# A change to a kernel

A Trainium2 kernel in raw Bass. Each change is traced through the code before it is run; then its result is given, and at the end why.

## The inputs

From the reference program:

~~~python
D_MODEL = 1024
BATCH = 1
SEQ = 1024
DEPTH = 1
GRID_W = 64
CTX_LEN = 256
N_MIXERS = 3
HY_ORDER = 2
HY_FILTER_WIDTH = 64
HY_EMB_DIM = 33
HY_INNER_MLPS = 2
HY_DECAY_TARGET = 1e-2
HY_SHORT_DECAY_PCT = 0.3
HY_LONG_DECAY_PCT = 1.5
RW_HEAD_DIM = 64
RW_HEADS = D_MODEL // RW_HEAD_DIM
RW_DECAY_LORA = max(32, int(round(1.8 * D_MODEL ** 0.5 / 32)) * 32)
RW_A_LORA = max(32, int(round(1.8 * D_MODEL ** 0.5 / 32)) * 32)
RW_GATE_LORA = max(32, int(round(0.6 * D_MODEL ** 0.8 / 32)) * 32)
RW_GN_EPS = 64e-5
FN_GROUPS = 8
FN_GROUP_DIM = D_MODEL // FN_GROUPS
N_EXPERTS = 16
EC_CAPACITY = 2
D_FF_EXPERT = 2 * D_MODEL
LN_EPS = 1e-5
ADALN_EPS = 1e-6
DEEPNORM_ALPHA = (2 * DEPTH) ** 0.25
DEEPNORM_BETA = (8 * DEPTH) ** -0.25
F32 = jnp.float32
CHUNK = 64
CONV_W = 5
POOL_WINDOWS = (2, 4, 8, 16)
POOL_DIM = D_MODEL // 4
POOL_GROUP = POOL_DIM // len(POOL_WINDOWS)
SSD_DIM = 3 * D_MODEL // 8
SSD_HEAD_DIM = 64
SSD_HEADS = SSD_DIM // SSD_HEAD_DIM
SSD_GROUPS = 2
def setup_inputs(seed=0):
    out = dict(first_inputs(seed))
    for name, value in second_inputs(seed + 1).items():
        if name != "x":
            out[name + "_2"] = value
    return out
def setup_inputs(seed=0):
    import zlib
    import numpy as np
    out = dict(_drawn_inputs(seed))
    spreads = {}
    factors = {'hy_b_in': 2.868,
     'hy_conv_b': 3.181,
     'hy_f_freq': 8.0,
     'hy_b_out': 3.708,
     'ctx_2': 4.204,
     'c_ctx_2': 6.07,
     'norm1_g_2': 3.027,
     'norm2_g_2': 5.609,
     'pool_scale_2': 7.371,
     'ssd_conv_b_2': 8.0,
     'ssd_d_2': 200.0,
     'ssd_norm_g_2': 5.367,
     'gdn_norm_g_2': 8.0}
    for name, (base, spread) in spreads.items():
        noise = np.random.default_rng([zlib.crc32(name.encode()), seed]).standard_normal(out[name].shape)
        drawn = base * np.exp(spread * noise) if base else spread * noise
        out[name] = __import__('jax').numpy.asarray(drawn.astype(out[name].dtype))
    for name, factor in factors.items():
        out[name] = (out[name] * factor).astype(out[name].dtype)
    return out
~~~

## The kernel

This version passes the check below. Parts that the changes do not touch are left out, as marked.

~~~python
import math
from collections import namedtuple
from contextlib import ExitStack
import concourse.bass as bass
import numpy as np
from concourse import mybir
F32 = mybir.dt.float32
U32 = mybir.dt.uint32
ALU = mybir.AluOpType
ACT = mybir.ActivationFunctionType
AX_X = mybir.AxisListType.X
ds = bass.ds
P = 128
D = 1024
KT = D // P
T = 1024
TT = T // P
BANK = 512
HALF = T // BANK
GRID_W = 64
ROWS = T // GRID_W
CTX = 256
# ... lines 23 to 30 left out
KINDS = 3
Q = 256
NQ = D // Q
# ... lines 34 to 40 left out
EW = 512
# ... lines 42 to 45 left out
COLS = {}
def _place_columns():
    at = 0
# ... lines 49 to 52 left out
        COLS[name] = (at, n)
# ... lines 54 to 59 left out
def signals(nc, stage, names, pool_dma=""):
    sems = {n: nc.alloc_semaphore(f"{stage}_{n}") for n in names.split()}
    OPEN_SIGNALS.extend(sems.values())
    sems.update({n: nc.alloc_semaphore(f"{stage}_{n}") for n in pool_dma.split()})
    return namedtuple("Signals", sems)(*sems.values())
# ... lines 65 to 70 left out
class Steps:
    def __init__(self, engine, sem):
        self.engine, self.sem, self.base, self.n = engine, sem, 0, 0
    def did(self, instruction):
        instruction.then_inc(self.sem, 1)
        self.n += 1
        return self.n
    def wait(self, n=None):
        self.engine.wait_ge(self.sem, self.base + (self.n if n is None else n))
    def link(self, instruction):
        self.did(instruction)
        self.wait()
MV_COLS = 4 * BANK
MV_SLOT_K = 2
MV_SLOTS = KT // MV_SLOT_K
MV_GROUPS = 6
MOD_GROUPS = 3
ROW_BANK, COL_BANK = 6, 7
ADA_AT = 64
LATE_ROW_BANK, LATE_COL_BANK, LATE_COL_AT = 1, 0, 256
GROUPS_IN, GROUPS_LATE = (1, 2, 5), (3, 4)
def mod_columns(m, group):
    return m.ps[:, COL_BANK, 16 * group:16 * group + 16].rearrange("p (j b) -> p b j", b=4)
def ada_columns(m, group, bank=COL_BANK, at=ADA_AT):
    return m.ps[:, bank, at + 32 * group:at + 32 * group + 32].rearrange("p (j b c) -> p b j c", b=4, c=2)
def mod_weights(m, group, kp):
    name, first = ("mod_w", group) if group < MOD_GROUPS else ("ada_w", group - MOD_GROUPS)
    return m.dram[name][:, kp * MV_SLOT_K:(kp + 1) * MV_SLOT_K, first * MV_COLS:(first + 1) * MV_COLS]
def matvec(nc, m, lhs, k, w, bank=ROW_BANK):
    for j in range(4):
        last = nc.tensor.matmul(m.ps[32 * j:32 * j + 32, bank, :], lhs[:, k, :], w[:, j * BANK:(j + 1) * BANK],
                                start=(k == 0), stop=(k == KT - 1))
    return last
def rows_to_columns(nc, m, rows, group, bank=COL_BANK, at=ADA_AT):
# ... lines 105 to 110 left out
        last = nc.tensor.matmul(out, rows[:, b * P:(b + 1) * P], rhs, start=True, stop=True)
    return last
def load_input_chunk(sp, m, kind, c):
    at = kind * D + c * BANK
    sp.dma_start(m.w_in[:, c], m.dram["hy_w_in"][:, :, at:at + BANK]).then_inc((m.ahead.w0, m.ahead.w1)[c], 16)
def filter_weights(m):
    early = m.dft[:].rearrange("p n u f -> p (n u f)")
    return early[:, 4 * TT * Q:4 * TT * Q + 4 * Q].rearrange("p (s d c) -> p s d c", s=2, d=2)
def load_filter(sp, m, j):
# ... lines 120 to 127 stand in the diff
    ready = (s.w0, s.w1, s.w2, s.w3)
    x_in = (s.x0, s.x1, s.x2, s.x3, s.x4, s.x5, s.x6, s.x7)
    hT = m.hT
    dead = (hT[:].rearrange("p k t -> p (k t)"), m.dft[:].rearrange("p n u f -> p (n u f)"))
    slot_at = lambda j: dead[j // 2][:, (j % 2) * MV_SLOT_K * MV_COLS:(j % 2 + 1) * MV_SLOT_K * MV_COLS].rearrange("p (k n) -> p k n", n=MV_COLS)
# ... lines 133 to 149 left out
    ):
# ... lines 151 to 155 left out
        def _(sp):
            sp.dma_start(m.cols[:], m.dram["cols"]).then_inc(s.params, 16)
# ... lines 158 to 160 left out
            sp.dma_start(pos_cols[:], m.dram["pos"][:, 0, BANK:D]).then_inc(s.x0, 16)
            for t in range(TT):
                sp.dma_start(m.X[:, t, :], m.dram["x"][:, t, :]).then_inc(x_in[t], 16)
                sp.dma_start(pos_rows[:, t, :], m.dram["pos"][:, t, 0:BANK]).then_inc(x_in[t], 16)
            sp.dma_start(m.ident[:], m.dram["ident"]).then_inc(s.ident, 16)
            for slot in range(MV_SLOTS):
                sp.dma_start(slot_at(slot), m.dram["mod_w"][:, slot * MV_SLOT_K:(slot + 1) * MV_SLOT_K, 0:MV_COLS]
# ... lines 168 to 173 stand in the diff
        def _(act):
            act.wait_ge(s.params, 64)
            nc.scalar.activation(m.lhs_mod[:], m.cols[:, c_at:c_at + KT].unsqueeze(2).broadcast_to([P, KT, 32]), ACT.Silu
                                 ).then_inc(s.silu, 1)
            nc.scalar.activation(m.lhs_ada[:].rearrange("p k (r c) -> p k r c", c=2),
                                 m.cols[:, c2_at:c2_at + 2 * KT].rearrange("p (k c) -> p k c", c=2).unsqueeze(2)
                                 .broadcast_to([P, KT, 16, 2]), ACT.Silu)
            act.wait_ge(s.freq, 2)
            freq = m.cols[:, COLS["f_freq"][0]:COLS["f_freq"][0] + 1]
            for layer in range(3):
                act.wait_ge(s.mlp_mm, layer + 1)
                nc.scalar.activation(arg[:], mlp_ps, ACT.Identity, bias=fb[:, layer:layer + 1], scale=freq).then_inc(s.mlp_raw, 1)
# ... lines 186 to 198 left out
            for g in [*range(KT), *range(BY_ACT, 2 * KT)]:
                k, h = g % KT, g // KT
                act.wait_ge(s.hT_mm, g + 1)
                nc.scalar.activation(hT[:, k, h * BANK:(h + 1) * BANK], m.ps[:, g % T_BANKS, :], ACT.Identity,
                                     bias=m.mod[:, k:k + 1], scale=m.mod[:, KT + k:KT + k + 1]).then_inc(s.hT0, 1)
        @block.tensor
        def _(pe):
# ... lines 206 to 214 left out
            def turned(g):
                k, h = g % KT, g // KT
                if g == 0:
                    pe.wait_ge(s.ident, 16)
# ... lines 219 to 241 left out
        def _(v):
            st = Steps(v, s.vec)
            freq = m.cols[:, COLS["f_freq"][0]:COLS["f_freq"][0] + 1]
            nc.vector.memset(m.ones[:], 1.0).then_inc(s.vec, 1)
            st.n += 1
            v.wait_ge(s.params, 64)
            for at, name in ((0, "f_b1"), (1, "f_b2")):
                first, n = COLS[name]
                nc.vector.tensor_scalar(fb[:, at:at + n], m.cols[:, first:first + n], freq, None, ALU.mult).then_inc(s.freq, 1)
# ... lines 251 to 257 left out
            def arrive(t):
# ... lines 259 to 263 left out
                st.wait()
                st.did(nc.vector.bn_aggr(mv[:, t, :], mom[:, t, :, :].rearrange("p a b -> p (a b)")))
            def spread(h):
                st.wait()
# ... lines 268 to 291 left out
            for t in range(H, TT):
                nc.vector.tensor_scalar(m.X[:, t, :], m.X[:, t, :], mv[:, t, 0:1], rstd[:, t:t + 1], ALU.subtract, ALU.mult
                                        ).then_inc(s.xhat, 1)
            v.wait_ge(s.mod, 2)
            for g in range(KT, BY_ACT):
                k = g - KT
                v.wait_ge(s.hT_mm, g + 1)
# ... lines 299 to 310 stand in the diff
        nc.sbuf_tensor("h_larger", [P, TT, Q], F32) as hab,
# ... lines 312 to 400 stand in the diff
            def filter_pair(g):
                j, r = g // 4, g % 4
                pe.wait_ge(s.w3pq, 2 * j + 2)
                if g:
                    pe.wait_ge(s.gen_read, 2 * g)
                for a in range(2):
                    rows = slice(a * FW, (a + 1) * FW)
                    last = nc.tensor.matmul(m.ps[:, GEN_BANK + a, :], m.featT[rows, r::4],
                                            w3pq[rows].rearrange("p d c -> p (d c)"), start=True, stop=True)
                last.then_inc(s.gen_mm, 1)
            def norms(j):
                pe.wait_ge(s.sums, j + 1)
                if j:
                    pe.wait_ge(s.taps, j)
                nc.tensor.matmul(m.ps[0:1, COL_BANK, ROW_AT:ROW_AT + Q], m.ones[:, 0:1], hsum[:, j % 2, :], start=True, stop=True)
                for c in range(2):
                    at = NORM_AT + 2 * j + c
# ... lines 418 to 485 stand in the diff
                nc.vector.tensor_tensor(w3pq[:, 1, :], w3[:, j % 2, 0, :], w3[:, j % 2, 1, :], ALU.subtract).then_inc(s.w3pq, 1)
# ... lines 487 to 507 stand in the diff
            def direct(j, st):
                b = j % 2
                v.wait_ge(s.norm_mm, j + 1)
                v.wait_ge(bias_in[b], 16 * (j // 2 + 1))
                st.link(nc.vector.tensor_tensor(first[:, 1, :], m.ps[0:1, COL_BANK, ROW_AT:ROW_AT + Q], bias[:, b, :], ALU.mult))
                nc.vector.tensor_tensor(taps[0:1, b, 0, 0, :], taps[0:1, b, 0, 0, :], first[:, 1, :], ALU.add).then_inc(s.taps, 1)
            def scaled_taps(st):
                sums = m.ps[:, COL_BANK, NORM_AT:NORM_AT + 2 * KT].rearrange("p (o k) -> p o k", o=2)
                v.wait_ge(s.norm_mm, N_IT)
                st.link(nc.vector.tensor_scalar(vt[:, 3, :], sums[:, 0, :], float(T) * T, None, ALU.mult))
                st.link(nc.vector.tensor_tensor(vt[:, 3, :], sums[:, 1, :], vt[:, 3, :], ALU.mult))
                st.link(nc.vector.reciprocal(vt[:, 4, :], vt[:, 3, :]))
                last = (KINDS - 1) * KT
                for j in range(3):
# ... lines 522 to 565 stand in the diff
            st.did(nc.vector.tensor_tensor(m.mod[:, 16:N_MOD], m.ps[:, COL_BANK, 16:N_MOD], b, ALU.add))
            ada = m.ps[:, COL_BANK, ADA_AT + 64:ADA_AT + 2 * N_MOD].rearrange("p (n c) -> p c n", c=2)
            bias2 = m.cols[:, COLS["ada_b"][0] + 32:COLS["ada_b"][0] + N_MOD]
            for c in range(2):
                st.did(nc.vector.tensor_tensor(m.ada[:, c, 32:N_MOD], ada[:, c, :], bias2, ALU.add))
            st.wait()
# ... lines 572 to 574 left out
            part = m.ada[:, 0, 4 * KT:5 * KT]
            st.did(nc.vector.scalar_tensor_tensor(part, part, 1.0, g, ALU.add, ALU.mult))
def long_conv_stage(nc, m):
    s = signals(nc, "conv", "z0 z1 z2 taps1 mm copied k_free z_free y inv_mm inv_read vec tr_mm turned turned_odd", "stored")
    N_IT = 2 * NQ
# ... lines 580 to 584 left out
    with (
        nc.sbuf_tensor("k_sums", [P, U, 5, 2, Q], F32) as kc,
        nc.sbuf_tensor("class_pairs", [P, 4, 2, Q], F32) as s1,
# ... lines 588 to 590 left out
    ):
        half_of = lambda buffer, h: buffer[:, 4 * h:4 * h + 4, :].rearrange("p k n -> p (k n)")
        z, x, early_taps = m.conv_buffers
# ... lines 594 to 597 left out
        ahead = m.conv_ahead
# ... lines 599 to 611 left out
        def seq(slot):
            return m.dram["seq"][slot]
        @block.sync
        def _(sp):
            def load_taps(i):
                sp.dma_start(pq[i % 2], m.dram["taps"][i]).then_inc(taps_in[i % 2], 16)
            def load_z(i):
                sp.wait_ge(s.mm, z_unit(i - 1, 1) + 4)
                if i < NQ:
                    sp.wait_ge(m.seq_stored[i % 2], (NQ + i // 2 + 1) * 16)
# ... lines 622 to 644 left out
        def _(pe):
            def sums(n, half, u, terms):
# ... lines 647 to 683 left out
            def turn(g):
                q, par = g // 4, g % 2
                if q < NQ - 1:
                    pe.wait_ge(out_in[q], 16)
                else:
                    pe.wait_ge(s.inv_read, 4 * (N_IT - 1) + 2 * par + 2)
                if g < RING:
                    pe.wait_ge(s.copied, k_unit(N_IT - 1, 1) + 5)
                elif by_vector(g - RING):
                    pe.wait_ge(s.turned_odd, by_vector(g - RING))
                else:
                    pe.wait_ge(s.turned, by_scalar(g - RING))
                for j in range(4):
                    last = nc.tensor.transpose(m.ps[:, g % RING, j * P:(j + 1) * P],
                                               out_of[q][:, 4 * par + j, (g // 2 % 2) * P:(g // 2 % 2 + 1) * P], m.ident[:])
                last.then_inc(s.tr_mm, 1)
# ... lines 700 to 828 left out
def gate_row(nc, m, s, gate, out, bank, by=1.0):
# ... lines 830 to 846 left out
LEFT, RIGHT = slice(0, HN), slice(HN, EW)
# ... lines 848 to 850 left out
    for kind, w in enumerate((gate, up)):
        sp.dma_start(to[:, a, kind * HK:(kind + 1) * HK, :], w[:, a:KT:2, cols]).then_inc(sem, 16)
def mixer_out_stage(nc, m, name, deep, gate, scale, shift, d_router, d_gate, d_up):
# ... lines 854 to 859 left out
    with (
# ... lines 861 to 864 left out
        nc.sbuf_tensor(f"{name}_bias", [P, D], F32) as bias,
# ... lines 866 to 879 left out
    ):
# ... lines 881 to 893 left out
        hT = m.mixT
# ... lines 895 to 947 left out
        def _(pe):
# ... lines 949 to 961 left out
            def late(n):
                order, kp = n // MV_SLOTS, n % MV_SLOTS
# ... lines 964 to 1022 left out
        def _(act):
# ... lines 1024 to 1030 left out
            def turned(g):
                h, k = g // KT, g % KT
                act.wait_ge(s.tr_mm, g + 1)
                nc.scalar.activation(hT[:, k, h * BANK:(h + 1) * BANK], m.ps[:, 2 + g % 4, :], ACT.Identity,
                                     bias=shift[:, k:k + 1], scale=scale[:, k:k + 1]).then_inc(s.hT, 1)
# ... lines 1036 to 1203 left out
    cols = input_weights(q)
    sp.dma_start(m.w_in2[:, q % 2, :, 0:cols.stop - cols.start], m.dram["w_in2"][:, :, cols]
                 ).then_inc((m.ahead.w0, m.ahead.w1)[q % 2], 16)
def experts_stage(nc, m, name, d_gate, d_up, d_down, nf, scale, shift, gate, by=1.0, before_next=False):
    EU = 2
    FU = EU * nf
    N = E * nf
    TURNS = E // EU
    PRODUCTS, COPIES, SUMS = 7, 3, 4
    spent = [sem for sem in m.signals if sem not in m.first_raw]
    if before_next:
        m.ahead = signals(nc, "ahead_in", "ctx w0 w1")
# ... lines 1216 to 1219 left out
    with (
        nc.sbuf_tensor(f"{name}_wsums", [P, 3, 2 * HK, HN], F32) as wsum,
# ... lines 1222 to 1224 left out
        nc.sbuf_tensor(f"{name}_xsums", [P, 2, 4, HK, HT], F32) as xs,
# ... lines 1226 to 1327 left out
            def product(bank, at, tokens, weights):
                for k in range(HK):
                    for kind, out in ((0, LOW), (1, HIGH)):
                        last = nc.tensor.matmul(m.ps[out, bank, at], tokens(k), weights(kind * HK + k),
                                                start=(k == 0), stop=(k == HK - 1))
                last.then_inc(s.p_mm, 1)
# ... lines 1334 to 1535 left out
def final_norm_stage(nc, m, name):
    s = signals(nc, name, "a0 a1 a2 a3 a4 a5 a6 a7 params eps square std inv done stored")
    arrived = (s.a0, s.a1, s.a2, s.a3, s.a4, s.a5, s.a6, s.a7)
    with (
        nc.sbuf_tensor(f"{name}_g", [P, D], F32) as g,
        nc.sbuf_tensor(f"{name}_squares", [P, 2, D], F32) as sq,
        nc.sbuf_tensor(f"{name}_eps", [P, 1], F32) as eps,
# ... lines 1543 to 1578 left out
PAD = CONV // 2
TA = T + CTX
# ... lines 1581 to 1588 left out
CONV_T = XBC_T + QKV_T
# ... lines 1590 to 1622 left out
        ctx, ring = m.ctx, m.w_in2
# ... lines 1624 to 1630 left out
        w_in, stored = (m.ahead.w0, m.ahead.w1), (s.st0, s.st1)
# ... lines 1632 to 1678 left out
            def product(g, q, at, width, first, n):
                if g >= 6:
                    pe.wait_ge(s.p_read, g - 5)
                if g == CONV_T + 6:
                    pe.wait_ge(s.small, 1)
                for k in range(KT):
                    last = nc.tensor.matmul(m.ps[0:width, g % 6, 0:n], ring[:, q % 2, k, at:at + width],
                                            hT[:, k, first:first + n], start=(k == 0), stop=(k == KT - 1))
                last.then_inc(s.p_mm, 1)
# ... lines 1688 to 1920 left out
        order = ([8, 9] + list(range(TT)), [9, 8] + list(range(TT))[::-1])
# ... lines 1922 to 2205 left out
Q_SCALE = float(HD) ** -0.5
def gdn_prep_stage(nc, m, t):
# ... lines 2208 to 2213 left out
    NS = NP_ * 2 * PAIRS
# ... lines 2215 to 2217 left out
    with (
        nc.sbuf_tensor("gdn_v", [P, PAIRS, TP], F32) as vc,
        nc.sbuf_tensor("gdn_steps", [P, 2, 2 * PAIRS], F32) as steps,
        nc.sbuf_tensor("gdn_eps", [P, 2], F32) as eps,
# ... lines 2222 to 2380 left out
        self.c, self.par = c, c % 2
    def at(self, k, j=0):
# ... lines 2383 to 2385 left out
def gdn_stage(nc, m, t):
# ... lines 2387 to 2412 left out
    ):
        NV = PAIRS * HD
        bank = lambda d, j, at=0: m.ps[:, 4 * d + j, at:at + NV].rearrange("p (k c) -> p k c", k=PAIRS)
# ... lines 2416 to 2419 left out
        first = lambda d: bank(d, 0)
        second = lambda d: bank(d, 0, NV)
        product, change, front = (lambda d: bank(d, 1)), (lambda d: bank(d, 2)), (lambda d: bank(d, 3))
# ... lines 2423 to 2657 left out
        def _(v):
# ... lines 2659 to 2744 left out
            for c in range(N_STEPS + 1):
                n = Step(c) if c < N_STEPS else None
                before = Step(c - 1) if c else None
# ... lines 2748 to 2851 left out
def constant_tables():
# ... lines 2853 to 2866 left out
    window = np.exp(-t01[:, None] * np.abs(deltas)[None, :])
# ... lines 2868 to 2870 left out
    ahead, back = [], []
    for r in range(4):
        turn = 2 * np.pi * (((4 * f + r)[:, None] * (2 * f + 1)[None, :]) % (4 * T)) / (4 * T)
# ... lines 2874 to 2919 left out
def layout(a):
# ... lines 2921 to 2943 left out
    pool_at, z_at, xbc_at, dt_at, qkv_at, gate_at, a_at, b_at, end = (0, 256, 640, 1536, 1548, 2700, 3084, 3096, 3108)
# ... lines 2945 to 2954 left out
        at = (g % 2) * 64
# ... lines 2956 to 2962 left out
def release(nc, m, spent):
    for sem in spent:
        nc.release_semaphore(sem)
        m.signals.remove(sem)
def two_block_kernel(nc, dram):
    m = Things()
    m.dram, m.signals = dram, OPEN_SIGNALS
    part = lambda j, c=None: slice(j * KT, (j + 1) * KT)
    by_expert = lambda w: w.rearrange("e (k p) n -> e p k n", p=P)
    m.ps = nc.alloc_psum_tensor("banks", [P, 8, BANK], F32)
    m.dram["seq"] = nc.dram_tensor("d_seq", [5 * NQ, P, TT, Q], F32).ap()
    m.dram["taps"] = nc.dram_tensor("d_taps", [2 * NQ, P, 2, TT, Q], F32).ap()
# ... lines 2975 to 2981 left out
        nc.sbuf_tensor("cols", [P, N_COLS], F32) as m.cols,
        nc.sbuf_tensor("ident", [P, P], F32) as m.ident,
# ... lines 2984 to 2989 left out
    ):
        m.lhs_ada = first_block.enter_context(nc.sbuf_tensor("silu_c2", [P, KT, 32], F32, side="right"))
        with ExitStack() as later:
            m.X = later.enter_context(nc.sbuf_tensor("x_block1", [P, TT, D], F32))
            first_mix = ExitStack()
            with (
                nc.sbuf_tensor("feat_t", [P, T // 2], F32, side="right") as m.featT,
                nc.sbuf_tensor("dft", [P, 18, 2, 2 * P], F32, side="right") as m.dft,
            ):
                with (
# ... lines 3000 to 3009 stand in the diff
                m.mixT = first_mix.enter_context(nc.sbuf_tensor("mix1", [P, KT, T], F32))
                first_weights = ExitStack()
                m.w_out = first_weights.enter_context(nc.sbuf_tensor("w_out1", [P, KT, D], F32))
                m.ahead = signals(nc, "ahead1", "w0 w1")
                long_conv_stage(nc, m)
            mixer_out_stage(nc, m, "out1", True, m.mod[:, part(2)], m.mod[:, part(4)], m.mod[:, part(3)], m.dram["router"],
# ... lines 3016 to 3039 left out
            with nc.sbuf_tensor("w_out2", [P, KT, D], F32, side="right") as m.w_out:
                mixer_gdn(nc, m)
                m.X = later.enter_context(nc.sbuf_tensor("x_block2", [P, TT, D], F32))
# ... lines 3043 to 3051 left out
    dram = {name[2:]: nc.dram_tensor(name, a.shape, F32, kind="ExternalInput").ap() for name, a in arrays.items()}
# ... lines 3053 to 3056 left out
~~~

## The check

Each version is built for the chip and then run in the instruction-level simulator with its race detector on. The run must end, and the outputs must be finite and agree with the reference within bounds. A version can fail by a data race, a semaphore race, a deadlock, NaN or inf, wrong values, a read of memory that it has not written, or a refusal by the build. The simulator fills memory that was never written with NaN and refuses most reads of bytes that still belong to an earlier tile.

## Change 1, to the kernel above

~~~diff
--- before.py
+++ after.py
@@ -120,8 +120,9 @@
     b, w3 = j % 2, filter_weights(m)
     for a in range(2):
         sp.dma_start(w3[a * FW:(a + 1) * FW, b], m.dram["f_w3"][:, :, j * Q:(j + 1) * Q]).then_inc((m.ahead.w3_0, m.ahead.w3_1)[b], 16)
-    sp.dma_start(m.window[:, b], m.dram["window"][j % NQ]).then_inc((m.ahead.win0, m.ahead.win1)[b], 16)
     sp.dma_start(m.f_bias[:, b, :], m.dram["f_bias"][:, j * Q:(j + 1) * Q]).then_inc((m.ahead.direct0, m.ahead.direct1)[b], 16)
+def load_window(sp, m, j):
+    sp.dma_start(m.window[:], m.dram["window"][j % NQ]).then_inc(m.ahead.win, 16)
 def setup_stage(nc, m):
     s = signals(nc, "setup", "params ident x0 x1 x2 x3 x4 x5 x6 x7 w0 w1 w2 w3 silu freq mlp_mm mlp_raw mlp_arg mlp_sin vec var std inv xhat "
                              "row_mm row col_mm mod hT_mm hT0 hT1")
@@ -168,6 +169,7 @@
                              ).then_inc(ready[slot], 16)
             load_input_chunk(sp, m, 0, 0)
             load_filter(sp, m, 0)
+            load_window(sp, m, 0)
             load_input_chunk(sp, m, 0, 1)
             load_filter(sp, m, 1)
         @block.scalar
@@ -299,12 +301,11 @@
                 nc.vector.tensor_scalar(hT[:, k, BANK:T], m.ps[:, g % T_BANKS, :], m.mod[:, KT + k:KT + k + 1], m.mod[:, k:k + 1],
                                         ALU.mult, ALU.add).then_inc(s.hT1, 1)
 def hyena_in_stage(nc, m):
-    s = signals(nc, "in", "tables u_mm u_ready conv tr_mm staged pads bias vec mv0 mv1 mv_mm mv_row mv_col mods "
-                            "w3pq gen_mm gen_read pair sums norm_mm taps", "stored0 stored1 kept0 kept1")
+    s = signals(nc, "in", "tables u_mm first_kept third_kept bias_diff c11 q z_sum w c22 u_ready0 u_ready1 conv tr_mm staged pads vec mv0 mv1 mv_mm mv_row mv_col mods "
+                            "token_sums w_sums w3pq gen_mm gen_read pair sums norm_mm taps", "stored0 stored1 kept0 kept1")
     with (
         nc.sbuf_tensor("u_padded", [P, 2, T + 2], F32) as ub,
         nc.sbuf_tensor("u_conv", [P, 2, T], F32) as uc,
-        nc.sbuf_tensor("bias_now", [P, KT], F32) as bias_now,
         nc.sbuf_tensor("u_staged", [P, 2, TT, Q], F32) as stage,
         nc.sbuf_tensor("mod_row2", [P, BANK], F32) as mv_rows,
         nc.sbuf_tensor("f_w3_sum_diff", [P, 2, Q], F32) as w3pq,
@@ -312,89 +313,134 @@
         nc.sbuf_tensor("h_sums", [P, 2, Q], F32) as hsum,
         nc.sbuf_tensor("first_tap", [1, 2, Q], F32) as first,
         nc.sbuf_tensor("v_taps", [P, 5, KT], F32) as vt,
+        nc.sbuf_tensor("token_diff", [P, KT // 2, BANK], F32) as t3,
+        nc.sbuf_tensor("w_diff", [P, KT // 2, P], F32) as s3,
+        nc.sbuf_tensor("bias_diff", [P, KINDS * KT // 2], F32) as bias_diff,
         nc.Block() as block,
     ):
         N_IT = 2 * NQ
         NORM_AT, ROW_AT = 192, 256
         GEN_BANK = 2
+        KH = KT // 2
         hT, ring, win, bias, ahead = m.hT, m.w_in, m.window, m.f_bias, m.ahead
-        w3_in, win_in, bias_in = (ahead.w3_0, ahead.w3_1), (ahead.win0, ahead.win1), (ahead.direct0, ahead.direct1)
+        w3_in, bias_in = (ahead.w3_0, ahead.w3_1), (ahead.direct0, ahead.direct1)
         kept = (s.kept0, s.kept1)
         early = m.dft[:].rearrange("p n u f -> p (n u f)")
         taps = early[:, 0:4 * TT * Q].rearrange("p (s d t c) -> p s d t c", s=2, d=2, t=TT)
         w3 = filter_weights(m)
         MT = KT
-        UNITS = KINDS * MT
+        PAIRS_IN = KINDS * MT // 2
         ready = (ahead.w0, ahead.w1)
         m.seq_stored = stored = (s.stored0, s.stored1)
         in_x = lambda t, n: m.X[:, t:t + n, :].rearrange("p t d -> p (t d)")
         m.conv_buffers = (in_x(0, 2).rearrange("p (t c) -> p t c", c=Q), in_x(2, 2).rearrange("p (t c) -> p t c", c=Q),
                           in_x(4, 4).rearrange("p (d t c) -> p d t c", d=2, c=Q))
+        b11, b12, b21, b22 = (hT[:, a * KH:(a + 1) * KH, h * BANK:(h + 1) * BANK] for a in range(2) for h in range(2))
+        t2 = in_x(4, 2).rearrange("p (k n) -> p k n", n=BANK)
+        t4 = in_x(6, 2).rearrange("p (k n) -> p k n", n=BANK)
+        t1 = b12
+        def a_part(n, i, a):
+            c, at = n // 2 % 2, (2 * (n % 2) + i) * P
+            return ring[:, c, a * KH:(a + 1) * KH, at:at + P]
+        P1, P2, P6, P7, P5, P3, P4 = range(7)
+        done = lambda n, product: 7 * n + product + 1
+        SUM_BANKS, TURN_BANK = (0, 1, 5), 4
+        bank_of = lambda n, product: SUM_BANKS[(7 * n + product) % 3]
+        u_part = lambda i, h: ub[:, i, 1 + h * BANK:1 + (h + 1) * BANK]
         mv_in = (s.mv0, s.mv1)
-        mv_ring = m.X[:].rearrange("p t d -> p (t d)").rearrange("p (s k n) -> p s k n", s=2, k=MV_SLOT_K)
-        N_SLOTS = len(GROUPS_IN) * MV_SLOTS
-        slot_of = lambda unit: unit - 1 if 1 <= unit <= N_SLOTS else None
+        mv_ring = in_x(0, 4).rearrange("p (s n) -> p s n", s=2)
+        N_SLOTS = len(GROUPS_IN) * KT
+        slots_of = lambda n, part: [x for x in (4 * n + 2 * part, 4 * n + 2 * part + 1) if x < N_SLOTS]
         @block.sync
         def _(sp):
             def load_mv(n):
-                sp.dma_start(mv_ring[:, n % 2], mod_weights(m, GROUPS_IN[n // MV_SLOTS], n % MV_SLOTS)).then_inc(mv_in[n % 2], 16)
+                group, k = GROUPS_IN[n // KT], n % KT
+                name, at = ("mod_w", group) if group < MOD_GROUPS else ("ada_w", group - MOD_GROUPS)
+                sp.dma_start(mv_ring[:, n % 2], m.dram[name][:, k, at * MV_COLS:(at + 1) * MV_COLS]).then_inc(mv_in[n % 2], 16)
+            def next_mv(n, part):
+                for x in slots_of(n, part):
+                    if x + 2 < N_SLOTS:
+                        sp.wait_ge(s.mv_mm, x + 1)
+                        load_mv(x + 2)
             load_mv(0)
             load_mv(1)
-            for unit in range(UNITS):
-                kind, mt = unit // MT, unit % MT
-                if 2 <= unit <= 2 * N_IT and unit % 2 == 0:
-                    j = unit // 2 - 1
+            for n in range(PAIRS_IN):
+                next_mv(n, 0)
+                next_mv(n, 1)
+                if 1 <= n <= N_IT:
+                    j = n - 1
                     sp.wait_ge(s.taps, j + 1)
                     sp.dma_start(m.dram["taps"][j], taps[:, j % 2]).then_inc(kept[j % 2], 16)
                     if j + 2 < N_IT:
                         load_filter(sp, m, j + 2)
-                if unit == 2 * N_IT + 1:
+                if n + 1 < N_IT:
+                    sp.wait_ge(s.gen_read, 8 * (n + 1))
+                    load_window(sp, m, n + 1)
+                if n == N_IT:
                     for b in range(2):
                         sp.wait_ge(kept[b], NQ * 16)
                     sp.dma_start(m.dft[:], m.dram["dft"]).then_inc(s.tables, 16)
-                if mt % 4 == 3 and kind + 1 < KINDS:
-                    sp.wait_ge(s.u_mm, 2 * unit + 2)
-                    load_input_chunk(sp, m, kind + 1, mt // 4)
-                n = slot_of(unit)
-                if n is not None and n + 2 < N_SLOTS:
-                    sp.wait_ge(s.mv_mm, n + 1)
-                    load_mv(n + 2)
+                kind, c = n // 4, n // 2 % 2
+                if n % 2 == 1 and kind + 1 < KINDS:
+                    sp.wait_ge(s.u_mm, 7 * (n + 1))
+                    load_input_chunk(sp, m, kind + 1, c)
+            z, x, early_taps = m.conv_buffers
+            sp.wait_ge(s.mv_mm, N_SLOTS)
             sp.wait_ge(m.seq_stored[0], (2 * (NQ // 2) + 1) * 16)
-            z, x, early_taps = m.conv_buffers
             sp.dma_start(z, m.dram["seq"][2 * NQ]).then_inc(m.conv_ahead.z, 16)
+            sp.dma_start(x, m.dram["seq"][0]).then_inc(m.conv_ahead.x, 16)
+            sp.wait_ge(s.u_mm, 7 * PAIRS_IN)
             sp.dma_start(early_taps, m.dram["taps"][0]).then_inc(m.conv_ahead.taps0, 16)
-            sp.dma_start(x, m.dram["seq"][0]).then_inc(m.conv_ahead.x, 16)
             sp.wait_ge(s.tables, 16)
         @block.gpsimd
         def _(pool):
-            with pool.Fori(0, KINDS) as kind:
-                for q in range(NQ):
-                    pool.wait_ge(s.staged, kind * (2 * MT) + 4 * (q + 1))
-                    pool.dma_start(m.dram["seq"][ds(kind * NQ + q, 1)].rearrange("a p t c -> (a p) t c"),
-                                   stage[:, q % 2]).then_inc(stored[q % 2], 16)
+            def weight_sums(n):
+                kind, c = n // 4, n // 2 % 2
+                a11, a12, a21, a22 = (a_part(n, i, a) for i in range(2) for a in range(2))
+                if n % 2 == 0:
+                    pool.wait_ge(ready[c], (kind + 1) * 16)
+                if n:
+                    pool.wait_ge(s.u_mm, done(n - 1, P7))
+                nc.gpsimd.tensor_tensor(s3[:], a11, a21, ALU.subtract).then_inc(s.w_sums, 1)
+                pool.wait_ge(s.w_sums, 4 * n + 1)
+                nc.gpsimd.tensor_tensor(a21, a21, a22, ALU.add).then_inc(s.w_sums, 1)
+                pool.wait_ge(s.w_sums, 4 * n + 2)
+                pool.wait_ge(s.u_mm, done(n, P1))
+                nc.gpsimd.tensor_tensor(a11, a21, a11, ALU.subtract).then_inc(s.w_sums, 1)
+                pool.wait_ge(s.w_sums, 4 * n + 3)
+                pool.wait_ge(s.u_mm, done(n, P2))
+                nc.gpsimd.tensor_tensor(a12, a12, a11, ALU.subtract).then_inc(s.w_sums, 1)
+            def store(n):
+                pool.wait_ge(s.staged, 4 * (n + 1))
+                pool.dma_start(m.dram["seq"][n], stage[:, n % 2]).then_inc(stored[n % 2], 16)
+            for n in range(PAIRS_IN):
+                weight_sums(n)
+                pool.wait_ge(s.third_kept, n + 1)
+                pool.wait_ge(s.q, n + 1)
+                nc.gpsimd.tensor_tensor(u_part(1, 0), u_part(1, 0), u_part(0, 1), ALU.add).then_inc(s.z_sum, 1)
+                if n:
+                    store(n - 1)
+            store(PAIRS_IN - 1)
         @block.tensor
         def _(pe):
-            def turn(unit):
-                mt = unit % MT
+            def turn(n, i, par):
+                unit = 2 * n + i
+                g = 2 * unit + par
                 pe.wait_ge(s.conv, unit + 1)
-                for par in range(2):
-                    n = 2 * unit + par
-                    if n >= 2:
-                        pe.wait_ge(s.staged, n - 1)
-                    for j in range(4):
-                        last = nc.tensor.transpose(
-                            m.ps[:, 4 + par, j * P:(j + 1) * P],
-                            uc[:, mt % 2, 4 * P * (j % 2) + 2 * par + j // 2:4 * P * (j % 2 + 1):4], m.ident[:])
-                    last.then_inc(s.tr_mm, 1)
-            def matvec_slot(n):
-                order, kp = n // MV_SLOTS, n % MV_SLOTS
-                pe.wait_ge(mv_in[n % 2], (n // 2 + 1) * 16)
-                if kp == 0 and order:
+                if g:
+                    pe.wait_ge(s.staged, g)
+                for j in range(4):
+                    last = nc.tensor.transpose(
+                        m.ps[:, TURN_BANK, j * P:(j + 1) * P],
+                        uc[:, i, 4 * P * (j % 2) + 2 * par + j // 2:4 * P * (j % 2 + 1):4], m.ident[:])
+                last.then_inc(s.tr_mm, 1)
+            def matvec_slot(x):
+                order, k = x // KT, x % KT
+                pe.wait_ge(mv_in[x % 2], (x // 2 + 1) * 16)
+                if k == 0 and order:
                     pe.wait_ge(s.mv_row, order)
                 lhs = m.lhs_mod if GROUPS_IN[order] < MOD_GROUPS else m.lhs_ada
-                for j in range(MV_SLOT_K):
-                    last = matvec(nc, m, lhs, kp * MV_SLOT_K + j, mv_ring[:, n % 2, j, :])
-                last.then_inc(s.mv_mm, 1)
+                matvec(nc, m, lhs, k, mv_ring[:, x % 2]).then_inc(s.mv_mm, 1)
             def matvec_columns(order):
                 pe.wait_ge(s.mv_row, order + 1)
                 rows_to_columns(nc, m, mv_rows, GROUPS_IN[order]).then_inc(s.mv_col, 1)
@@ -418,68 +464,108 @@
                     last = nc.tensor.matmul(m.ps[:, COL_BANK, at:at + 1], hsum[:, j % 2, c * P:(c + 1) * P], m.ones[:, 0:1],
                                             start=True, stop=True)
                 last.then_inc(s.norm_mm, 1)
-            for unit in range(UNITS):
-                kind, mt = unit // MT, unit % MT
-                c = mt // 4
-                if mt % 4 == 0:
-                    pe.wait_ge(ready[c], (kind + 1) * 16)
-                for h in range(HALF):
-                    g = 2 * unit + h
-                    if g >= 2:
-                        pe.wait_ge(s.u_ready, g - 1)
-                    for k in range(KT):
-                        last = nc.tensor.matmul(m.ps[:, g % 2, :], ring[:, c, k, (mt % 4) * P:(mt % 4 + 1) * P],
-                                                hT[:, k, h * BANK:(h + 1) * BANK], start=(k == 0), stop=(k == KT - 1))
-                    last.then_inc(s.u_mm, 1)
-                    if g < 4 * N_IT:
-                        filter_pair(g)
-                    if h == 1 and 2 <= unit <= 2 * N_IT and unit % 2 == 0:
-                        norms(unit // 2 - 1)
-                if unit:
-                    turn(unit - 1)
-                n = slot_of(unit)
-                if n is not None:
-                    matvec_slot(n)
-                before = slot_of(unit - 1)
-                if before is not None and before % MV_SLOTS == MV_SLOTS - 1:
-                    matvec_columns(before // MV_SLOTS)
-            turn(UNITS - 1)
+            def product(n, which, w, x):
+                for k in range(KH):
+                    last = nc.tensor.matmul(m.ps[:, bank_of(n, which), :], w[:, k, :], x[:, k, :], start=(k == 0), stop=(k == KH - 1))
+                last.then_inc(s.u_mm, 1)
+            for n in range(PAIRS_IN):
+                a11, a12, a21, a22 = (a_part(n, i, a) for i in range(2) for a in range(2))
+                if n % 2 == 0:
+                    pe.wait_ge(ready[n // 2 % 2], (n // 4 + 1) * 16)
+                if n:
+                    pe.wait_ge(s.w, n)
+                    pe.wait_ge(s.c22, n)
+                product(n, P1, a11, b11)
+                if n:
+                    pe.wait_ge(s.u_ready0, n)
+                product(n, P2, a12, b21)
+                if n < N_IT:
+                    filter_pair(4 * n)
+                for x in slots_of(n, 0):
+                    matvec_slot(x)
+                if n == 0:
+                    pe.wait_ge(s.token_sums, 2)
+                pe.wait_ge(s.w_sums, 4 * n + 3)
+                if n:
+                    pe.wait_ge(s.u_ready1, n)
+                product(n, P6, a11, t2)
+                if n < N_IT:
+                    filter_pair(4 * n + 1)
+                if n:
+                    turn(n - 1, 0, 0)
+                pe.wait_ge(s.first_kept, n + 1)
+                product(n, P7, s3, t3)
+                if n:
+                    turn(n - 1, 0, 1)
+                if n == 0:
+                    pe.wait_ge(s.token_sums, 4)
+                pe.wait_ge(s.c11, n + 1)
+                product(n, P5, a21, t1)
+                if n:
+                    turn(n - 1, 1, 0)
+                if 1 <= n <= N_IT:
+                    norms(n - 1)
+                if n < N_IT:
+                    filter_pair(4 * n + 2)
+                for x in slots_of(n, 1):
+                    matvec_slot(x)
+                before = 4 * n - 1
+                if 0 <= before < N_SLOTS and before % KT == KT - 1:
+                    matvec_columns(before // KT)
+                pe.wait_ge(s.w_sums, 4 * n + 4)
+                pe.wait_ge(s.q, n + 1)
+                product(n, P3, a12, b22)
+                if n:
+                    turn(n - 1, 1, 1)
+                if n < N_IT:
+                    filter_pair(4 * n + 3)
+                pe.wait_ge(s.third_kept, n + 1)
+                product(n, P4, a22, t4)
+            for i in range(2):
+                for par in range(2):
+                    turn(PAIRS_IN - 1, i, par)
         @block.scalar
         def _(act):
-            act.wait_ge(s.pads, 2)
-            for unit in range(UNITS):
-                kind, mt = unit // MT, unit % MT
-                if mt == 0:
-                    act.wait_ge(s.bias, kind + 1)
-                if unit >= 2:
-                    act.wait_ge(s.conv, unit - 1)
-                for h in range(HALF):
-                    g = 2 * unit + h
-                    act.wait_ge(s.u_mm, g + 1)
-                    nc.scalar.activation(ub[:, mt % 2, 1 + h * BANK:1 + (h + 1) * BANK], m.ps[:, g % 2, :],
-                                         ACT.Identity, bias=bias_now[:, mt:mt + 1]
-                                         ).then_inc(s.u_ready, 1)
-                n = slot_of(unit)
-                if n is not None and n % MV_SLOTS == MV_SLOTS - 1:
-                    act.wait_ge(s.mv_mm, n + 1)
-                    if n >= MV_SLOTS:
-                        act.wait_ge(s.mv_col, n // MV_SLOTS)
+            b_at = COLS["b_in"][0]
+            act.wait_ge(s.bias_diff, 1)
+            for n in range(PAIRS_IN):
+                act.wait_ge(s.u_mm, done(n, P1))
+                if n:
+                    act.wait_ge(s.conv, 2 * n - 1)
+                nc.scalar.activation(u_part(0, 1), m.ps[:, bank_of(n, P1), :], ACT.Identity,
+                                     bias=m.cols[:, b_at + 2 * n:b_at + 2 * n + 1]).then_inc(s.first_kept, 1)
+                act.wait_ge(s.u_mm, done(n, P7))
+                if n:
+                    act.wait_ge(s.conv, 2 * n)
+                nc.scalar.activation(u_part(1, 0), m.ps[:, bank_of(n, P7), :], ACT.Identity,
+                                     bias=bias_diff[:, n:n + 1]).then_inc(s.third_kept, 1)
+                if slots_of(n, 1) and slots_of(n, 1)[-1] % KT == KT - 1:
+                    order = slots_of(n, 1)[-1] // KT
+                    act.wait_ge(s.mv_mm, (order + 1) * KT)
+                    if order:
+                        act.wait_ge(s.mv_col, order)
                     nc.scalar.copy(mv_rows[:], m.ps[:, ROW_BANK, :]).then_inc(s.mv_row, 1)
         @block.vector
         def _(v):
+            w_at, b_at = COLS["conv_w"][0], COLS["conv_b"][0]
+            nc.vector.tensor_tensor(t3[:], b22, b12, ALU.subtract).then_inc(s.token_sums, 1)
             nc.vector.memset(ub[:, :, 0:1], 0.0).then_inc(s.pads, 1)
             nc.vector.memset(ub[:, :, T + 1:T + 2], 0.0).then_inc(s.pads, 1)
-            w_at, b_at = COLS["conv_w"][0], COLS["conv_b"][0]
-            def collect(unit):
-                kind, mt = unit // MT, unit % MT
-                n = kind * NQ + mt // 2
-                if mt % 2 == 0 and n >= 2:
+            v.wait_ge(s.token_sums, 1)
+            nc.vector.tensor_tensor(t2, t3[:], b11, ALU.add).then_inc(s.token_sums, 1)
+            v.wait_ge(s.token_sums, 2)
+            nc.vector.tensor_tensor(t1, b12, b11, ALU.subtract).then_inc(s.token_sums, 1)
+            nc.vector.tensor_tensor(t4, b21, t2, ALU.subtract).then_inc(s.token_sums, 1)
+            in_at = COLS["b_in"][0]
+            nc.vector.tensor_tensor(bias_diff[:], m.cols[:, in_at + 1:in_at + KINDS * KT:2], m.cols[:, in_at:in_at + KINDS * KT:2],
+                                    ALU.subtract).then_inc(s.bias_diff, 1)
+            def collect(n, i, par):
+                if i == 0 and par == 0 and n >= 2:
                     v.wait_ge(stored[n % 2], n // 2 * 16)
-                for par in range(2):
-                    v.wait_ge(s.tr_mm, 2 * unit + par + 1)
-                    nc.vector.tensor_copy(
-                        stage[:, n % 2, 4 * par:4 * par + 4, (mt % 2) * P:(mt % 2 + 1) * P],
-                        m.ps[:, 4 + par, :].rearrange("p (j c) -> p j c", c=P)).then_inc(s.staged, 1)
+                v.wait_ge(s.tr_mm, 4 * n + 2 * i + par + 1)
+                nc.vector.tensor_copy(
+                    stage[:, n % 2, 4 * par:4 * par + 4, i * P:(i + 1) * P],
+                    m.ps[:, TURN_BANK, :].rearrange("p (j c) -> p j c", c=P)).then_inc(s.staged, 1)
             def sum_diff(j):
                 v.wait_ge(w3_in[j % 2], 32 * (j // 2 + 1))
                 nc.vector.tensor_tensor(w3pq[:, 0, :], w3[:, j % 2, 0, :], w3[:, j % 2, 1, :], ALU.add).then_inc(s.w3pq, 1)
@@ -487,21 +573,26 @@
             def windowed(g):
                 j, r = g // 4, g % 4
                 if r == 0:
-                    v.wait_ge(win_in[j % 2], 16 * (j // 2 + 1))
+                    v.wait_ge(ahead.win, 16 * (j + 1))
                     if j >= 2:
                         v.wait_ge(kept[j % 2], 16 * (j // 2))
                 v.wait_ge(s.gen_mm, g + 1)
                 for a in range(2):
                     nc.vector.tensor_tensor(taps[:, j % 2, :, 2 * r + a, :], m.ps[:, GEN_BANK + a, :].rearrange("p (d c) -> p d c", d=2),
-                                            win[:, j % 2, 2 * r + a, :].unsqueeze(1).broadcast_to([P, 2, Q]), ALU.mult
+                                            win[:, 2 * r + a, :].unsqueeze(1).broadcast_to([P, 2, Q]), ALU.mult
                                             ).then_inc(s.gen_read, 1)
+            def larger(j, st):
+                b = j % 2
+                v.wait_ge(s.gen_read, 8 * j + 8)
+                if j:
+                    v.wait_ge(s.sums, j)
+                st.link(nc.vector.tensor_tensor(first[:, 0, :], taps[0:1, b, 0, 0, :], taps[0:1, b, 1, 0, :], ALU.add))
+                st.link(nc.vector.tensor_scalar(taps[0:1, b, :, 0, :], first[:, 0:1, :].broadcast_to([1, 2, Q]), 0.5, None, ALU.mult))
+                st.did(nc.vector.tensor_reduce(hab[:], taps[:, b].rearrange("p d t c -> p t c d"), AX_X, ALU.max,
+                                               apply_absolute_value=True))
             def magnitudes(j, st):
                 b = j % 2
-                v.wait_ge(s.gen_read, 8 * j + 8)
-                st.link(nc.vector.tensor_tensor(first[:, 0, :], taps[0:1, b, 0, 0, :], taps[0:1, b, 1, 0, :], ALU.add))
-                st.link(nc.vector.tensor_scalar(taps[0:1, b, :, 0, :], first[:, 0:1, :].broadcast_to([1, 2, Q]), 0.5, None, ALU.mult))
-                st.link(nc.vector.tensor_reduce(hab[:], taps[:, b].rearrange("p d t c -> p t c d"), AX_X, ALU.max,
-                                                apply_absolute_value=True))
+                st.wait()
                 if j >= 2:
                     v.wait_ge(s.norm_mm, j - 1)
                 nc.vector.tensor_reduce(hsum[:, b, :], hab[:].rearrange("p t c -> p c t"), AX_X, ALU.add).then_inc(s.sums, 1)
@@ -522,44 +613,83 @@
                     at = w_at + j * KINDS * KT + last
                     st.did(nc.vector.tensor_tensor(vt[:, j, :], m.cols[:, at:at + KT], vt[:, 4, :], ALU.mult))
                 st.link(nc.vector.tensor_tensor(vt[:, 3, :], m.cols[:, b_at + last:b_at + last + KT], vt[:, 4, :], ALU.mult))
-            gen = Steps(v, s.pair)
-            sum_diff(0)
-            for unit in range(UNITS):
+            def added(n, product, out, kept):
+                v.wait_ge(s.u_mm, done(n, product))
+                return nc.vector.tensor_tensor(out, m.ps[:, bank_of(n, product), :], kept, ALU.add)
+            def convolve(n, i):
+                unit = 2 * n + i
                 kind, mt = unit // MT, unit % MT
-                if mt == 0:
-                    v.wait_ge(s.u_ready, 2 * unit)
-                    at = kind * MT + COLS["b_in"][0]
-                    nc.vector.tensor_scalar(bias_now[:], m.cols[:, at:at + MT], 1.0, None, ALU.mult).then_inc(s.bias, 1)
-                if unit < 2 * N_IT:
-                    windowed(2 * unit)
-                    windowed(2 * unit + 1)
-                if unit % 2 == 1 and unit // 2 + 1 < N_IT:
-                    sum_diff(unit // 2 + 1)
-                if 2 <= unit <= 2 * N_IT and unit % 2 == 0:
-                    direct(unit // 2 - 1, gen)
-                if unit == 2 * N_IT:
-                    scaled_taps(gen)
                 if kind == KINDS - 1:
                     tap = lambda j: vt[:, j, mt:mt + 1]
                     tap_bias = vt[:, 3, mt:mt + 1]
                 else:
-                    tap = lambda j: m.cols[:, w_at + j * KINDS * KT + kind * MT + mt:w_at + j * KINDS * KT + kind * MT + mt + 1]
-                    tap_bias = m.cols[:, b_at + kind * MT + mt:b_at + kind * MT + mt + 1]
-                x = ub[:, mt % 2]
-                o = uc[:, mt % 2, :]
-                v.wait_ge(s.u_ready, 2 * unit + 2)
-                if unit >= 2:
+                    tap = lambda j: m.cols[:, w_at + j * KINDS * KT + unit:w_at + j * KINDS * KT + unit + 1]
+                    tap_bias = m.cols[:, b_at + unit:b_at + unit + 1]
+                x = ub[:, i]
+                o = uc[:, i, :]
+                if i == 0:
+                    v.wait_ge(s.c11, n + 1)
+                    v.wait_ge(s.u_ready0, n + 1)
+                else:
+                    v.wait_ge(s.c22, n + 1)
+                    v.wait_ge(s.u_ready1, n + 1)
+                if n:
                     v.wait_ge(s.tr_mm, 2 * unit - 2)
                 nc.vector.tensor_scalar(o, x[:, 1:T + 1], tap(1), tap_bias, ALU.mult, ALU.add).then_inc(s.vec, 1)
                 v.wait_ge(s.vec, 2 * unit + 1)
                 nc.vector.scalar_tensor_tensor(o, x[:, 0:T], tap(0), o, ALU.mult, ALU.add).then_inc(s.vec, 1)
                 v.wait_ge(s.vec, 2 * unit + 2)
                 nc.vector.scalar_tensor_tensor(o, x[:, 2:T + 2], tap(2), o, ALU.mult, ALU.add).then_inc(s.conv, 1)
-                if unit:
-                    collect(unit - 1)
-                if unit % 2 == 1 and unit < 2 * N_IT:
-                    magnitudes(unit // 2, gen)
-            collect(UNITS - 1)
+            gen = Steps(v, s.pair)
+            sum_diff(0)
+            v.wait_ge(s.pads, 2)
+            for n in range(PAIRS_IN):
+                v.wait_ge(s.first_kept, n + 1)
+                if n:
+                    v.wait_ge(s.conv, 2 * n - 1)
+                added(n, P2, u_part(0, 0), u_part(0, 1)).then_inc(s.c11, 1)
+                if n < N_IT:
+                    windowed(4 * n)
+                if 1 <= n <= N_IT:
+                    larger(n - 1, gen)
+                v.wait_ge(s.c11, n + 1)
+                added(n, P6, u_part(0, 1), u_part(0, 1)).then_inc(s.q, 1)
+                if n < N_IT:
+                    windowed(4 * n + 1)
+                if n:
+                    collect(n - 1, 0, 0)
+                if 1 <= n <= N_IT:
+                    magnitudes(n - 1, gen)
+                if n:
+                    collect(n - 1, 0, 1)
+                v.wait_ge(s.z_sum, n + 1)
+                if n:
+                    v.wait_ge(s.conv, 2 * n)
+                added(n, P5, u_part(1, 1), u_part(1, 0)).then_inc(s.c22, 1)
+                added(n, P5, u_part(0, 1), u_part(0, 1)).then_inc(s.w, 1)
+                if n:
+                    collect(n - 1, 1, 0)
+                if n < N_IT:
+                    windowed(4 * n + 2)
+                if 1 <= n <= N_IT:
+                    direct(n - 1, gen)
+                if n == N_IT:
+                    scaled_taps(gen)
+                v.wait_ge(s.w, n + 1)
+                added(n, P3, u_part(0, 1), u_part(0, 1)).then_inc(s.u_ready0, 1)
+                if n:
+                    collect(n - 1, 1, 1)
+                if n < N_IT:
+                    windowed(4 * n + 3)
+                if n + 1 < N_IT:
+                    sum_diff(n + 1)
+                convolve(n, 0)
+                v.wait_ge(s.c22, n + 1)
+                added(n, P4, u_part(1, 0), u_part(1, 0)).then_inc(s.u_ready1, 1)
+                convolve(n, 1)
+            for i in range(2):
+                for par in range(2):
+                    collect(PAIRS_IN - 1, i, par)
             st = Steps(v, s.mods)
             v.wait_ge(s.mv_col, len(GROUPS_IN))
             b = m.cols[:, COLS["mod_b"][0] + 16:COLS["mod_b"][0] + N_MOD]
@@ -3000,10 +3130,10 @@
                     nc.sbuf_tensor("silu_c", [P, KT, 32], F32) as m.lhs_mod,
                     nc.sbuf_tensor("hT", [P, KT, T], F32) as m.hT,
                     nc.sbuf_tensor("w_in_ring", [P, 2, KT, BANK], F32) as m.w_in,
-                    nc.sbuf_tensor("window", [P, 2, TT, Q], F32) as m.window,
+                    nc.sbuf_tensor("window", [P, TT, Q], F32) as m.window,
                     nc.sbuf_tensor("bias_row", [1, 2, Q], F32) as m.f_bias,
                 ):
-                    m.ahead = signals(nc, "ahead0", "w0 w1 w3_0 w3_1 win0 win1 direct0 direct1")
+                    m.ahead = signals(nc, "ahead0", "w0 w1 w3_0 w3_1 win direct0 direct1")
                     m.conv_ahead = signals(nc, "conv_ahead", "z x taps0")
                     setup_stage(nc, m)
                     hyena_in_stage(nc, m)
~~~

### Trace

1. Inventory, in diff order.
- `load_filter` loses its window load. `load_window` fills a single `m.window` and uses one semaphore, `win`.
- Setup issues `load_window(sp, m, 0)`.
- `hyena_in_stage` gets new signals and buffers `t3`, `s3`, `bias_diff`, and drops `bias_now`. T1, T2 and T4 go into `hT` and `m.X`.
- Product banks are (0,1,5), the turn bank is 4, the generator uses 2 and 3, and rows and columns use 6 and 7.
- SP, Pool, PE, ACT and Vector loops are rewritten over 12 pairs with seven products each.
- `magnitudes` splits into `larger` and `magnitudes`. `convolve` and `added` are new.
- The `window` allocation is halved and the ahead signals are renamed.

2. Algebra. Pool forms S3=a11-a21, S1=a21+a22, S2=S1-a11, S4=a12-S2. Vector forms t3=b22-b12, t2=t3+b11, t1=b12-b11, t4=b21-t2. C11=P1+P2, U2=P1+P6, U3=U2+P7, C22=U3+P5, C12=U2+P5+P3, C21=U3+P4. The last sign is right because t4 is negated. Bias: P1 carries b0, P7 carries b1-b0, so U3 carries b1 and U2 carries b0. Each output gets one correct bias.

3. Is a product bank overwritten early? The bank is (7n+product)%3, so each product must follow the reader of the third product before it. P1(n) follows P5(n-1): `s.w, n` and `s.c22, n`. P2 follows P3: `u_ready0`. P6 follows P4: `u_ready1`. P7 follows P1: `first_kept`. P5 follows P2: `c11`. P3 follows P6: `q`. P4 follows P7: `third_kept`. All seven are guarded at n=0, 5 and 11.

4. Do in-place weight sums damage an operand? S1 in a21 follows S3 through `4 * n + 1`. S2 overwrites a11 after `done(n, P1)`, and S4 overwrites a12 after `done(n, P2)`. P6, P7 and P5 come after `4 * n + 3`, P3 after `4 * n + 4`. `s3` reuse waits for P7 of n-1. At n=1 the chunk reload waits for u_mm 14, past P4(1). Each Q7 core stays on its own partitions. This closes.

5. Tokens: t1 overwrites b12 only after `token_sums` 2, when t3 and t2 are written; P1 reads only b11. t2 and t4 occupy X tiles 4 to 7, while `mv_ring` is now tiles 0 to 3, 2×2048 columns. At the end z and x wait for mv_mm 24, and `early_taps` waits for u_mm 84. No overlap remains.

6. `ub` and `uc`. For n=1, ACT writes u(0,1) after conv 1 and u(1,0) after conv 2; Vector's P2 add waits for conv 1 and its P5 add for conv 2. Pool's z_sum follows q and third_kept; w follows z_sum. The first tap of unit 2n+1 waits for tr_mm 4n, the last turn of the previous occupant. Pads are waited for before the loop. Closed.

7. Window: `load_window(n+1)` waits for gen_read 8(n+1), all eight reads of window n. The read waits for 16(j+1), with only one such DMA in flight. Taps slots wait for `kept`, 16 at j=2 and 48 at j=7. `hab` in `larger` waits for sums j; `magnitudes` waits for the whole `pair` count.

8. Deadlock? At n=3, Vector performs P2 add, windowed 12, larger 2, P6 add, windowed 13, collect(2,0,0), magnitudes 2. PE norms(2) needs sums 3, already issued there, and taps 2 from n=2. Pool's store(2) needs staged 12, after P3(3), whose w_sums 16 came first. SP's taps 3 precedes filter load 4, which `sum_diff(4)` needs later in the same Vector trip. mv slots 12 and 13 were loaded at n=2. ACT's row copy needs mv_mm 16 and mv_col 1, the latter from PE at n=2. No cycle. Last trip: four turns and four collects alternate, staged reaching 48.

9. Stores: `stored[n % 2]` receives six per parity; sequence 8 is the fifth even store, 80, which matches the SP wait. Space: 8192+2048+48 added, 8192+32 removed, about 2 KiB net in this stage; the total cannot be formed from the printed lines.

10. Bank 7 remains. PE writes it in `norms` and `rows_to_columns`; Vector reads it in `direct` at partition 0, columns 256 to 511. Can `matvec_columns` run beside `direct`? Its condition `before % KT == KT - 1` with before=4n-1 holds at n=2, 4, 6. In those trips `norms(n - 1)` comes first, then `filter_pair(4 * n + 2)`, slots, then columns.

11. At n=2: norms(1) raises norm_mm to 2. Filter 10 waits for gen_read 20, windowed 9, which precedes direct(1) on Vector. Slots 10 and 11 wait only for `mv_in`, since k is 2 and 3. `matvec_columns(0)` waits for mv_row 1, set by ACT in trip 1. Vector does windowed 10, then `direct(1, gen)` reads bank 7. No wait places columns after that read (taps 2), and none places the read after mv_col 1.

12. At n=6 no slots remain (26 exceeds 23), so columns(2) follow filter 26 directly, while Vector may be between windowed 26 and direct(5). The columns differ (group columns below 256 against 256 up), but the Trainium skill's PSUM page says a TensorE write and a VectorE read of one bank and quadrant collide even at disjoint columns.

13. Did the old waits close this? Columns ran at units 5, 9, 13, norms at even units. At unit 5, `turn(4)` waited for conv 5, which Vector issues after direct(1) of unit 4. That separation went with the rewritten loop; now both fall in one trip.

14. Weighing: data paths, banks 0 to 5, ring reuse and progress all close. The unordered pair is the column matmuls against `direct` in bank 7, at trips 2, 4 and 6. Whether the two overlap in time depends on the schedule: windowed takes longer than a few short matmuls. A detector that judges by ordering meets it at trip 2; one that judges by addresses or by time may not. The forecast is a PSUM bank conflict, with real doubt.

Verdict before the run: it fails with a data race (chance of passing: 44 in 100).

### Result

The version failed with a data race.

~~~text
PsumBankConflict: PSUM bank conflict (core 0): DVE READ(banks) and the earlier PE WRITE(banks) both use PSUM bank 7, partitions 0-31, and nothing orders them: the earlier instruction is PE instruction #289 and engine DVE is only synchronized with PE instructions through #278.
Prior Instruction I-985 :  PE Matmult out=[dt.float32@banks_set+3602:[[4096, 128], [4, 4]]] in=[dt.float32@ident_set:[[128, 128], [32, 4]], dt.float32@mod_row2_set+256:[[512, 128], [1, 128]]] start_tensor_calc=True stop_tensor_calc=True tile_size=(128, 128) tile_position=(0, 0) 
Current Instruction I-2031 : DVE TensorTensor wait:S[ahead0_direct1]>=16 out=[dt.float32@first_tap_set+256:[[512, 1], [1, 256]]] in=[dt.float32@banks_set+3840:[[4096, 1], [1, 256]], dt.float32@bias_row_set+256:[[512, 1], [1, 256]]] op=AluOpType.mult  update:S[in_pair]++1
~~~

## Trying a fix

Step 11 found this: offset 3602 is bank 7 column 18, group 1 with b=2, so `matvec_columns(0)`; offset 3840 is column 256, and `ahead0_direct1` at 16 means `direct(1)`. Placing the columns ahead of `norms` lets `norm_mm` order them.

~~~diff
--- before.py
+++ after.py
@@ -504,4 +504,7 @@
                 if n:
                     turn(n - 1, 1, 0)
+                before = 4 * n - 1
+                if 0 <= before < N_SLOTS and before % KT == KT - 1:
+                    matvec_columns(before // KT)
                 if 1 <= n <= N_IT:
                     norms(n - 1)
@@ -510,7 +513,4 @@
                 for x in slots_of(n, 1):
                     matvec_slot(x)
-                before = 4 * n - 1
-                if 0 <= before < N_SLOTS and before % KT == KT - 1:
-                    matvec_columns(before // KT)
                 pe.wait_ge(s.w_sums, 4 * n + 4)
                 pe.wait_ge(s.q, n + 1)
~~~

At trips 2, 4 and 6 `direct(n - 1)` waits for a `norm_mm` that now follows the columns. The preceding `turn(n - 1, 1, 0)` waits for `conv` 2n, issued after `direct(n - 2)`, so the other side is ordered too. No deadlock arises: `mv_row` 1 to 3 come from ACT trips 1, 3 and 5. Counts and space stay unchanged. The remaining risk is a later fault hidden by this one. Chance of passing: 80 in 100.

The patched version passed the check.

The pass confirms that order now holds both ways at trips 2, 4 and 6, which one moved block serves; the patched version was not run on a chip. The patch cures the fault and keeps the change's seven products. It gives up the columns' freedom to run beside `direct(n - 1)` and their place behind `filter_pair(4 * n + 2)` and the slots. No other printed place needs mending.

## Why change 1 failed

The deciding rule, in the Trainium skill's PSUM page, is that two engines conflict on a bank and quadrant even at disjoint columns. Before change 1, `turn(unit - 1)` waited for a conv issued after `direct`, and the next `norm_mm` covered the earlier columns. On a chip the harm comes if the two accesses overlap in time: a collision error and wrong reads (not run).

The trace in hindsight. The forecast was right, and by the true cause: steps 10 and 11 find the pair and trip 2, and step 13 correctly names the wait lost.

Step 3 is false where it says "All seven are guarded at n=0": the `if n:` lines skip the waits for P1, P2 and P6, so four are guarded there. Those three have no earlier product in the loop to wait for.

Step 14's "windowed takes longer than a few short matmuls" is a guess. Its doubt about the detector is settled: it judges by ordering and by bank, and stopped the failing version at trip 2. Trips 4 and 6 share the missing order, but that version never reached them; the patched version ran through all three.

To carry over. When a loop is reordered, list for each PSUM bank and 32-partition quadrant the reads and writes of every engine, disjoint columns and pairs of reads included, and find the waits that order each two accesses by different engines, one way or the other. An earlier increment on the writer's queue does not cover matmuls issued after it.
